# A change to a kernel

A Trainium2 kernel in Tile for eight cores. Each change is traced through the code before it is run; then its result is given, and at the end why.

## The inputs

From the reference program:

~~~python
D_MODEL = 1024
BATCH = 1
SEQ = 256
DEPTH = 2
GRID_W = 64
CTX_LEN = 256
ROPE_THETA = 10000.0
NORM_EPS = 1e-6
NEG_INF = -1e30
Q_BLOCK = 128
HEAD_DIM = 64
A_HEADS = 8
A_KV_HEADS = 2
B_HEADS = 8
B_KV_HEADS = 2
WINDOW = 128
A_Q_W = A_HEADS * HEAD_DIM
A_KV_W = A_KV_HEADS * HEAD_DIM
B_Q_W = B_HEADS * HEAD_DIM
B_KV_W = B_KV_HEADS * HEAD_DIM
EVEN_WIDTHS = (A_Q_W, A_KV_W, A_KV_W, B_Q_W, B_KV_W, B_KV_W)
EVEN_IN_W = sum(EVEN_WIDTHS)
EVEN_OUT_W = (A_HEADS + B_HEADS) * HEAD_DIM
C_HEADS = 8
C_Q_LORA = 384
C_KV_LORA = 256
C_NOPE = 128
C_ROPE = 64
C_V = 128
C_IN_W = C_Q_LORA + C_KV_LORA + C_ROPE
PEER_HEADS = 8
PEER_KEYS = 128
PEER_EXPERTS = PEER_KEYS * PEER_KEYS
PEER_KEY_DIM = 256
PEER_TOPK = 16
PEER_BLOCK = 128
N_EVEN = (DEPTH + 1) // 2
N_ODD = DEPTH // 2
kernel_name = "hybrid_gqa_swa_mla_peer_prefix_dit"
~~~

## The kernel

This version passes the check below. Parts that the changes do not touch are left out, as marked.

~~~python
import numpy as np
import concourse.bass as bass
from concourse import mybir
from concourse.kernels.custom_comms.mesh import (
    tile_mesh_allgather_device,
    tile_mesh_alltoall_device,
    tile_mesh_einops_device,
    tile_mesh_reducescatter_device,
)
BF = mybir.dt.bfloat16
F16 = mybir.dt.float16
F32 = mybir.dt.float32
# ... lines 13 to 16 left out
AX = mybir.AxisListType
# ... lines 18 to 34 left out
def _rope():
# ... lines 36 to 42 left out
    S = np.repeat(s, 2, axis=1)
# ... lines 44 to 55 left out
def kernel(tc, ins, outs):
    nc = tc.nc
    V, S, P, T, G = nc.vector, nc.scalar, nc.gpsimd, nc.tensor, nc.gpsimd
    sp = nc.sync
    pid = sp.partition_id()
# ... lines 61 to 76 left out
    for qt in range(2):
# ... lines 78 to 81 left out
    d_rope = nc.inline_tensor(rope_np.reshape(256, 128), name="c_rope")
    d_ropo = nc.inline_tensor(rope_own.reshape(512, 128), name="c_ropo")
    d_pc = nc.inline_tensor(pc, name="c_pc")
# ... lines 85 to 102 left out
    ):
        def acc(shape, dt=F32):
            return pacc.tile(shape, dt, name="acc")
        def mm(shape, dt=F32):
            return pmm.tile(shape, dt, name="mm")
        def tr(shape, dt=F32):
            return ptr.tile(shape, dt, name="tr")
        def after(inst, prev):
            tc.add_manual_dep(inst.ins, prev.ins.name, mybir.DependencyInfo(mybir.DependencyClass.NoSync, mybir.DependencyReason.DATA), reason="engine order")
        class Chain:
            def __init__(self, eng):
                self._eng, self._prev = eng, None
            def __getattr__(self, nm):
                f = getattr(self._eng, nm)
                def call(*a, **kw):
                    r = f(*a, **kw)
                    if self._prev is not None:
                        after(r, self._prev)
                    self._prev = r
                    return r
                return call
        fpool = tc.sbuf_pool(name="front", bufs=1, reuse_waits="tile")
        kp = fpool.__enter__()
        eps = cp.tile([128, 1], F32, name="eps")
        V.memset(eps[:], EPS)
        warm = cp.tile([128, 1], F32, name="warm")
        S.activation(warm[:], eps[:], ACT.Exp)
        idb = cp.tile([128, 128], BF, name="idb")
        idh = cp.tile([128, 128], F16, name="idh")
        idf = cp.tile([128, 128], F32, name="idf")
        pcs = cp.tile([128, 32], F32, name="pcs")
        vecs = cp.tile([37, 128], BF, name="vecs")
        vecb = cp.tile([96, 128], BF, name="vecb")
        cc = cp.tile([128, 2], BF, name="cc")
        sp.dma_start(out=cc[:, 0:1], in_=ins["c"][0].rearrange("(p o) -> p o", o=1))
        sp.dma_start(out=cc[:, 1:2], in_=ins["c_ctx"][:].rearrange("(p o) -> p o", o=1))
        modwa = wp.tile([128, 2048], BF, name="modwa", tag="tB1")
        sp.dma_start(out=modwa[:], in_=ins["mod_w"][0, :, 0:2048])
# ... lines 141 to 151 stand in the diff
        V.tensor_scalar(e1[:], e1[:], 1.0, None, op0=ALU.add)
        V.reciprocal(e1[:], e1[:])
        V.tensor_tensor(e1[:], e1[:], cc[:], op=ALU.mult)
        sl = cp.tile([128, 2, 2], F16, name="sl")
        V.tensor_copy(sl[:, 0], e1[:])
        V.tensor_tensor(sl[:, 1], e1[:], sl[:, 0], op=ALU.subtract)
        def mods_part(mw, n, tag):
            ps = tr([128, n, 2, 2])
            for b in range(n):
                T.matmul(ps[:, b].rearrange("p a b -> p (a b)"), lhsT=mw[:, b * 128 : (b + 1) * 128], rhs=sl[:].rearrange("p a b -> p (a b)"), start=True, stop=True)
            ms = cp.tile([128, n, 2], F32, name="ms" + tag)
            V.tensor_reduce(ms[:], ps[:].rearrange("p b h s -> p b s h"), axis=AX.X, op=ALU.add)
            return ms
        def mods_gather(ms, n, tag):
            mg = kp.tile([128, 8, 2 * n if n == 16 else 96], F32, name="mg" + tag, tag="mga" if n == 16 else "mgb")
            mg = mg[:, :, 0 : 2 * n]
            tile_mesh_allgather_device(tc, mg, ms[:].rearrange("p a b -> p (a b)"), "R p f -> S p R f", replica_groups=GROUPS)
            return mg
        def mods_sum(dst, mg, n, b0, E):
            E.tensor_reduce(dst, mg.rearrange("p r (b s) -> p b s r", s=2), axis=AX.X, op=ALU.add)
            E.tensor_tensor(dst, dst, vb[:, b0 : b0 + n].unsqueeze(2).to_broadcast([128, n, 2]), op=ALU.add)
        msa = mods_part(modwa, 16, "a")
        mga = mods_gather(msa, 16, "a")
        win = kp.tile([128, 8, 256], BF, name="win")
        cb = (pid // 4) * 768
        w0 = ins["even_w_in"][0]
        S_off = [(cb + (pid % 4) * 128, 0, 128), (cb + 512 + ((pid % 4) // 2) * 64, 128, 64), (cb + 640 + ((pid % 4) // 2) * 64, 192, 64)]
        V.tensor_copy(win[0:1, 0, 0:1], msa[0:1, 0, 0:1])
        for off, dst, n in S_off:
            sp.dma_start(
                out=win[:, :, dst : dst + n],
                in_=w0[:, bass.ds(off, n)].rearrange("(k p) n -> p k n", p=128),
            )
        V.tensor_copy(xs[0:1, 2, 0:1], msa[0:1, 0, 0:1])
        sp.dma_start(out=xs[:, 2:4, :], in_=ins["ctx"][0].rearrange("(t p) d -> p t d", p=128))
        modwb = wp.tile([128, 4096], BF, name="modwb", tag="tB0")
        V.tensor_copy(modwb[0:1, 0:1], msa[0:1, 0, 0:1])
# ... lines 189 to 206 stand in the diff
        ones = cp.tile([128, 1], F32, name="ones")
        V.memset(ones[:], 1.0)
        nhalf = cp.tile([128, 16], F32, name="nhalf")
        V.memset(nhalf[:], -0.5)
        def rstd(dst, ss, n, tag, prev=None):
            sh = list(ss.shape)
            t = st.tile(sh, F32, name="ln_" + tag)
            d = V.tensor_scalar(t[:], ss, 1.0 / n, EPS, op0=ALU.mult, op1=ALU.add)
            if prev is not None:
                after(d, prev)
            e = nhalf[0 : sh[0], :]
            if len(sh) == 3:
                e = e[:, 0 : sh[1] * sh[2]].rearrange("p (a b) -> p a b", a=sh[1])
            else:
                e = e[:, 0 : sh[1]]
            G.tensor_tensor(dst, t[:], e, op=ALU.pow)
        vcp = tr([128, 134], BF)
        T.transpose(vcp[:, 0:37], vecs[:], idb[0:37, 0:37])
        T.transpose(vcp[:, 38:134], vecb[:], idb[0:96, 0:96])
        vc = cp.tile([128, 37], F32, name="vc")
        V.tensor_copy(vc[:], vcp[:, 0:37])
        vb = cp.tile([128, 96], F32, name="vb")
        V.tensor_copy(vb[:], vcp[:, 38:134])
        mixn = lambda l: vc[:, 8 * l : 8 * l + 8]
        ffnn = lambda l: vc[:, 16 + 8 * l : 24 + 8 * l]
        def bc(ap, shape):
            return ap.to_broadcast(shape)
        def scaled(dst, m, g, E):
            E.tensor_scalar(dst, m, 1.0, None, op0=ALU.add)
            E.tensor_tensor(dst, dst, g.unsqueeze(2).to_broadcast([128, 8, 2]), op=ALU.mult)
        mv = [cp.tile([128, 48, 2], F32, name="mv%d" % l) for l in range(2)]
        am = [cp.tile([128, 8, 2], F32, name="am%d" % l) for l in range(2)]
        af = [cp.tile([128, 8, 2], F32, name="af%d" % l) for l in range(2)]
# ... lines 240 to 244 left out
        m0, m1 = mods_of(0), mods_of(1)
# ... lines 246 to 251 left out
        def load_u(l, gates, c0, E=None):
            raws = []
            for z, gate in enumerate(gates):
                i2 = c0 + z
                u = up.tile([128, 2, 1024], BF, name="u")
                if gate is not None:
                    (E or V).tensor_copy(u[0:1, 0, 0:1], gate)
                bulk(out=u[:], in_=ins["peer_u"][l, 256 * i2 : 256 * i2 + 256].rearrange("(i j) d -> j i d", j=128))
                raws.append(u)
            return raws
        def trans_u(u, vec, prev=None):
            ut = up.tile([128, 2, 8, 128], BF, name="u")
            for ii in range(2):
                p = tr([128, 8, 128], BF)
                for k in range(8):
                    tp = T.transpose(p[:, k, :], u[:, ii, k * 128 : (k + 1) * 128], idb[:])
                    if prev is not None and ii == 0 and k == 0:
                        after(tp, prev)
                if vec and ii:
                    V.tensor_copy(ut[:, ii], p[:])
                else:
                    S.copy(ut[:, ii], p[:])
            return ut
        def load_v(l, mg, gate=None):
            v = wp.tile([128, 16, 512], BF, name="v%d" % mg)
            if gate is not None:
                V.tensor_copy(v[0:1, 0, 0:1], gate)
            for i4 in range(2):
                bulk(out=v[:, 8 * i4 : 8 * i4 + 8, :], in_=ins["peer_v"][l, 1024 * i4 : 1024 * i4 + 1024, 512 * mg : 512 * mg + 512].rearrange("(i j) d -> j i d", j=128))
            return v
        def load_q(l):
            wq = wp.tile([128, 8, 256], BF, name="wq")
            bulk(out=wq[:], in_=ins["peer_w_query"][l].rearrange("(k p) n -> p k n", p=128))
            sk = wp.tile([128, 2, 128], BF, name="sk")
            bulk(out=sk[:], in_=ins["peer_sub_keys"][l, 0].rearrange("a n k -> n a k"))
            return wq, sk
        def trans_q(sk):
            kT = wp.tile([128, 2, 128], BF, name="kT")
            p = tr([128, 2, 128], BF)
            for a in range(2):
                T.transpose(p[:, a, :], sk[:, a, :], idb[:])
            V.tensor_copy(kT[:], p[:])
            return kT
        raw0 = load_u(0, [mga[0:1, 0, 0:1]] + [None] * 7, 0)
        uts0 = []
        xT = wp.tile([128, 8, 512], BF, name="xT", tag="tC")
        hT = wp.tile([128, 2, 8, 512], F16, name="hT", tag="tA")
        qacc = [acc([128, 256]) for _ in range(4)]
        def x_trans(s_, prev):
            for k4 in range(2):
                p = tr([128, 4, 256], BF)
                for kk in range(4):
                    for t in range(2):
                        k = 4 * k4 + kk
                        tp = T.transpose(p[:, kk, t * 128 : (t + 1) * 128], xs[:, 2 * s_ + t, k * 128 : (k + 1) * 128], idb[:])
                        if prev and kk == 0 and t == 0:
                            after(tp, prev[2])
                xo_ = xT[:, 4 * k4 : 4 * k4 + 4, 256 * s_ : 256 * s_ + 256]
                if k4:
                    ev = V.tensor_copy(xo_, p[:])
                else:
# ... lines 313 to 319 stand in the diff
                hi_ = S.activation(hT[:, 0, k, sl_], xT[:, k, sl_], ACT.Copy, scale=m0.am[:, k, s : s + 1])
                lo_ = V.scalar_tensor_tensor(hT[:, 1, k, sl_], xT[:, k, sl_], m0.am[:, k, s : s + 1], hT[:, 0, k, sl_], op0=ALU.mult, op1=ALU.subtract)
# ... lines 322 to 360 stand in the diff
            V.tensor_scalar(gt[:, i, :], gab[:, 2 * i, :], pcs[:, 1:2], 0.125 if i == 0 else 1.0, op0=ALU.mult, op1=ALU.mult)
            V.tensor_scalar(gg[:, i, :], gab[:, 2 * i + 1, :], pcs[:, 0:1], 0.125 if i == 0 else 1.0, op0=ALU.mult, op1=ALU.mult)
        V.tensor_tensor(gg[:], gg[:], gt[:], op=ALU.add)
        Cg = cp.tile([128, 2, 3, 64], F32, name="Cg")
        Sg = cp.tile([128, 2, 3, 64], F32, name="Sg")
        gx = cp.tile([128, 3, 64], F32, name="gx")
        for h in range(3):
            gh = gg[:, h // 2, :]
            V.tensor_copy(gx[:, h, :], gh)
            for t in range(2):
                V.tensor_tensor(Cg[:, t, h, :], rope[:, t, 0, :], gh, op=ALU.mult)
                V.tensor_tensor(Sg[:, t, h, 0::2], rope[:, t, 1, 0::2], gg[:, h // 2, 1::2], op=ALU.mult)
                V.tensor_tensor(Sg[:, t, h, 1::2], rope[:, t, 1, 1::2], gg[:, h // 2, 0::2], op=ALU.mult)
        snk = cp.tile([128, 2], F32, name="snk")
        sn16 = kp.tile([128, 2, 8], F32, name="sn16")
# ... lines 376 to 381 stand in the diff
        modw1 = wp.tile([128, 6144], BF, name="modw1", tag="tD")
        bulk(out=modw1[:], in_=ins["mod_w"][1])
        io8 = cp.tile([128, 128, 8], F16, name="io8")
# ... lines 385 to 479 stand in the diff
            for kt in range(4):
                for hl in range(2):
                    T.matmul(op[hs, 0:256], lhsT=vhl[:, hl, kt, :], rhs=pT[:, h, kt, :], start=(kt == 0 and hl == 0), stop=(kt == 3 and hl == 1))
            for kt in range(2):
                for hl in range(2):
                    T.matmul(op[hs, 256:512], lhsT=vhl[:, hl, 2 + kt, :], rhs=pT[:, h, 4 + kt, :], start=(kt == 0 and hl == 0), stop=(kt == 1 and hl == 1))
        osd = kp.tile([128, 8, 2, 64], F16, name="osd")
        opv = op[:].rearrange("p (s c t) -> p s c t", s=2, c=8)
        for s in range(2):
            sl_ = slice(32 * s, 32 * s + 32)
            S.copy(osd[:, :, 0, sl_], opv[:, s])
            V.tensor_tensor(osd[:, :, 1, sl_], opv[:, s], osd[:, :, 0, sl_], op=ALU.subtract)
        orc = kp.tile([128, 8, 128], F16, name="orc")
        tile_mesh_alltoall_device(tc, orc[:], osd[:].rearrange("p c h t -> p c (h t)"), replica_groups=GROUPS)
# ... lines 494 to 501 stand in the diff
                for hl in range(2):
                    T.matmul(att[:, m, :], lhsT=wout[:, r, m * 128 : (m + 1) * 128], rhs=orc[:, r, 64 * hl : 64 * hl + 64], start=(r == 0 and hl == 0), stop=(r == 7 and hl == 1))
        def gated_add(dst, x, g, y, nt):
            ns = g.shape[2]
            v = lambda a: a.rearrange("p k (s t) -> p k s t", s=ns)
            tmp = st.tile([128, 8, 64], F32, name="gtmp")
            tv = tmp[:, :, 0:nt]
            V.tensor_tensor(v(tv), v(y), g.unsqueeze(3).to_broadcast([128, 8, ns, nt // ns]), op=ALU.mult)
            V.tensor_tensor(dst, x, tv, op=ALU.add)
        def norm_mod(dst, x, a, b, nt, tag):
            ns = a.shape[2]
            v = lambda q: q.rearrange("p k (s t) -> p k s t", s=ns)
            bcs = lambda q: q.unsqueeze(3).to_broadcast([128, 8, ns, nt // ns])
            sqt = st.tile([128, 8, 64], F32, name="gtmp")
            sv = sqt[:, :, 0:nt]
            V.tensor_tensor(sv, x, x, op=ALU.mult)
            p = tr([64, 1])
            for k in range(8):
                T.matmul(p[0:nt, :], lhsT=sv[:, k, :], rhs=ones[:, 0:1], start=(k == 0), stop=(k == 7))
            hw = st.tile([128, 8, 64], F32, name="hw")
            hv = hw[:, :, 0:nt]
            V.tensor_tensor(v(hv), v(x), bcs(a), op=ALU.mult)
            rs = st.tile([64, 1], F32, name="rsn")
            rstd(rs[0:nt, :], p[0:nt, :], 1024, "n%d" % nt)
            rp = tr([128, 64])
            T.matmul(rp[:, 0:nt], lhsT=rs[0:nt, :].to_broadcast([nt, 128]), rhs=idf[0:nt, 0:nt], start=True, stop=True)
            V.tensor_tensor(hv, hv, rp[:, 0:nt].unsqueeze(1).to_broadcast([128, 8, nt]), op=ALU.mult)
            V.tensor_tensor(v(dst), v(hv), bcs(b), op=ALU.add)
            return hv
        def norm_low(dst, hv, hi, b, nt):
            ns = b.shape[2]
            v = lambda q: q.rearrange("p k (s t) -> p k s t", s=ns)
            V.tensor_tensor(hv, hv, hi, op=ALU.subtract)
            V.tensor_tensor(v(dst), v(hv), b.unsqueeze(3).to_broadcast([128, 8, ns, nt // ns]), op=ALU.add)
        x1 = st.tile([128, 8, 64], F32, name="x1")
        gated_add(x1[:], xst[:], m0.gm, att[:], 64)
        def peer(l, w, x, a, b, nt, hls):
            with tc.sbuf_pool(name="peer%d" % l, bufs=1, reuse_waits="tile") as kp:
                return peer_(kp, l, w, x, a, b, nt, hls)
        def peer_(kp, l, w, x, a, b, nt, hls):
            NT = 8 * nt
            ntt = nt // 16
            np_ = 2
            pw = nt // 2
            nt2 = ntt // 2
            n8 = 8 * nt
            w0 = n8
            h2s = kp.tile([128, 512], F16, name="h2s")
            h2v = h2s[:, 0:n8].rearrange("p (k t) -> p k t", k=8)
            hw = norm_mod(h2v, x, a, b, nt, "f%d" % l)
            h2a_ = wp.tile([128, 8 * 1024], F16, name="h2a", tag="tD")
            h2a = h2a_[:, 0 : 8 * w0].rearrange("p (r f) -> p r f", r=8)
            h2r = [h2a[:, :, 0:n8].rearrange("p r (k t) -> p r k t", k=8)]
            tile_mesh_allgather_device(tc, h2a, h2s[:, 0:w0], "R p f -> S p R f", replica_groups=GROUPS)
            if hls == 2:
                h2l = kp.tile([128, 512], F16, name="h2l")
                norm_low(h2l[:, 0:n8].rearrange("p (k t) -> p k t", k=8), hw, h2v, b, nt)
                h2b = h2a_[:, 8 * w0 : 8 * (w0 + n8)].rearrange("p (r f) -> p r f", r=8)
# ... lines 560 to 566 stand in the diff
                for p_ in range(2):
                    for k in range(8):
                        lastq = T.matmul(qps[p_][:, 0:NT], lhsT=w.wq[:, k, p_ * 128 : (p_ + 1) * 128], rhs=h2r[hl][:, :, k, :], start=(hl == 0 and k == 0), stop=(hl == hls - 1 and k == 7))
            for p_ in range(2):
                qo = [qT[:, z, p_, 0:NT].rearrange("p (g s q) -> p s g q", s=8, g=ntt) for z in range(2)]
                qi = qps[p_][:, 0:NT].rearrange("p (s g q) -> p s g q", s=8, g=ntt)
                S.copy(qo[0], qi)
                nc.vector.tensor_tensor(qo[1], qi, qo[0], op=ALU.subtract)
            sv = []
            for tt in range(ntt):
                if tt % nt2 == 0:
                    ps = (mm if tt == 0 else acc)([128, 2, 2, 128])
                for p_ in range(2):
                    for hl in range(2):
                        lt = qT[:, hl, p_, 128 * tt : 128 * tt + 128]
                        T.matmul(ps[:, tt % nt2, p_, :], lhsT=lt, rhs=w.kT[:, p_, :], start=(hl == 0), stop=(hl == 1))
                    sv.append(ps[:, tt % nt2, p_, :])
            V = Chain(nc.vector)
# ... lines 585 to 630 left out
                be = kp.tile([128, nt2, 16], F32, name="be")
# ... lines 632 to 656 left out
                tile_mesh_einops_device(tc, rcv[:], snd[:].rearrange("p t x k -> p (t x) k"), rearrange="R (S q) a k -> S q a R k", sizes={"S": 8}, replica_groups=GROUPS)
# ... lines 658 to 661 left out
            def spread(pt, rcv):
                ijg = kp.tile([128, 3, pw], F16, name="ijg%d" % pt)
                ps = tr([128, 3, pw], F16)
# ... lines 665 to 669 left out
            def gates(pt, ijg, pause, gpool=2):
                gs = wp.tile([128, 8, 16 * pw], F16, name="gs", tag="tB%d" % pt)
                gsv = gs[:].rearrange("p s (i t) -> p s i t", i=16)
                for g in range(pw // 8):
# ... lines 674 to 680 left out
                    for q4 in range(2):
                        ps = mm([128, 4, 128])
# ... lines 683 to 690 left out
            def experts(uord, eord, i0=0, i1=16):
                for i in range(i0, i1):
                    ps = acc([128, 512])
# ... lines 694 to 706 left out
            def down(pt, mg, vord):
# ... lines 708 to 716 left out
                for mi in range(4):
                    dst = ys[:, :, mi, pw * pt : pw * pt + pw]
                    src = pss[mi][:].rearrange("p (s t) -> p s t", s=8)
# ... lines 720 to 731 left out
            r1 = select(1, lambda: box.append(gates(0, spread(0, r0)[0], none)))
# ... lines 733 to 748 left out
            if l == 0:
                gsrc = g1[0:1, 0, 0, 0:1]
                nx_.mwin = wp.tile([128, 8, 704], BF, name="mwin", tag="tD")
                V.tensor_copy(nx_.mwin[0:1, 0, 0:1], gsrc)
                bulk(out=nx_.mwin[:], in_=ins["mla_w_in"][0].rearrange("(k p) n -> p k n", p=128))
                nx_.raw1 += load_u(1, [gsrc] * 3, 5, V)
                nx_.wuq = wp.tile([128, 3, 192], BF, name="wuq")
                bulk(out=nx_.wuq[:], in_=ins["mla_w_uq"][0].rearrange("(k p) n -> p k n", p=128))
                nx_.wukv = wp.tile([128, 2, 256], BF, name="wukv")
                bulk(out=nx_.wukv[:], in_=ins["mla_w_ukv"][0].rearrange("(k p) n -> p k n", p=128))
                nx_.w1 = K()
                nx_.w1.wq, nx_.sk1 = load_q(1)
            gate(1, g1)
            if l == 0:
                nx_.mwo = wp.tile([128, 8, 1024], BF, name="mwo", tag="tC")
                bulk(out=nx_.mwo[:], in_=ins["mla_w_out"][0].rearrange("(r p) n -> p r n", p=128))
            down(0, 1, {})
            down(1, 0, {})
            reduce(0)
            down(1, 1, {})
            reduce(1)
            return yr[:].rearrange("p g m t -> p (g m) t"), nx_
        mods_sum(mv[1][:], mgc, 48, 48, V)
        fpool.__exit__(None, None, None)
        w0_ = K()
        w0_.wq, w0_.kT, w0_.uts, w0_.v = wq0, kT0, uts0, vv0
        y0, mw = peer(0, w0_, x1[:], m0.af, m0.sf, 64, 2)
        scaled(am[1][:], mv[1][:, 8:16, :], mixn(1), G)
        scaled(af[1][:], mv[1][:, 32:40, :], ffnn(1), G)
        mw.w1.uts = [trans_u(mw.raw1[c], True, mw.vm) for c in range(3)]
        mw.w1.v = [load_v(1, mg, y0[0:1, 4, 0:1]) for mg in range(2)]
        x2 = st.tile([128, 8, 64], F32, name="x2", tag="xst")
        gated_add(x2[:], x1[:], m0.gf, y0, 64)
        mpool = tc.sbuf_pool(name="mla", bufs=1, reuse_waits="tile")
        kp = mpool.__enter__()
        mwin, wuq, wukv, mwo, raw1, w1_ = mw.mwin, mw.wuq, mw.wukv, mw.mwo, mw.raw1, mw.w1
        w1_.kT = trans_q(mw.sk1)
        ropo = cp.tile([64, 2, 64], F32, name="ropo")
        sp.dma_start(out=ropo[:], in_=d_ropo[bass.ds(pid * 64, 64), :].rearrange("p (c n) -> p c n", c=2))
        gm_ = cp.tile([128, 384], BF, name="gmla")
        for o_, nm_, n_ in ((0, "mla_q_nope_norm", 128), (128, "mla_q_rope_norm", 64), (192, "mla_k_nope_norm", 128), (320, "mla_k_rope_norm", 64)):
            sp.dma_start(out=gm_[:, o_ : o_ + n_], in_=ins[nm_][0:1, :].to_broadcast([128, n_]))
        scl = 192.0**-0.5
        gqs = cp.tile([128, 192], F32, name="gqs")
        V.tensor_scalar(gqs[:], gm_[:, 0:192], scl, None, op0=ALU.mult)
        gks = cp.tile([128, 192], F32, name="gks")
        V.tensor_copy(gks[:], gm_[:, 192:384])
        Cq = cp.tile([128, 2, 64], F32, name="Cq")
        Sq = cp.tile([128, 2, 64], F32, name="Sq")
        gpe = gqs[:, 128:192]
        for t in range(2):
            V.tensor_tensor(Cq[:, t], rope[:, t, 0, :], gpe, op=ALU.mult)
            V.tensor_tensor(Sq[:, t, 0::2], rope[:, t, 1, 0::2], gpe[:, 1::2], op=ALU.mult)
            V.tensor_tensor(Sq[:, t, 1::2], rope[:, t, 1, 1::2], gpe[:, 0::2], op=ALU.mult)
# ... lines 803 to 807 left out
        junk = kp.tile([128, 384], BF, name="junk")
# ... lines 809 to 832 left out
        ps = tr([128, 288], F16)
# ... lines 834 to 851 left out
        for qt in range(2):
# ... lines 853 to 858 left out
        for kt in range(4):
# ... lines 860 to 869 left out
        for qt in range(2):
# ... lines 871 to 878 left out
        for kt in range(4):
# ... lines 880 to 883 left out
        ps = tr([128, 2, 256], F16)
        for qt in range(2):
# ... lines 886 to 889 left out
        ps = tr([128, 512], F16)
        for kt in range(4):
# ... lines 892 to 897 left out
        for qt in range(2):
# ... lines 899 to 905 left out
            ps = tr([128, 4, 128], F16)
# ... lines 907 to 913 left out
        for kt in range(4):
# ... lines 915 to 939 left out
        sp.dma_start(out=out[0].rearrange("(r p) d -> p r d", r=8), in_=xg[:])
~~~

## The check

Each version is built for the chip and then run in the instruction-level simulator with its race detector on. The run must end, and the outputs must be finite and agree with the reference within bounds. A version can fail by a data race, a semaphore race, a deadlock, NaN or inf, wrong values, a read of memory that it has not written, or a refusal by the build. The simulator fills memory that was never written with NaN and refuses most reads of bytes that still belong to an earlier tile. Tile gives a tile its slot at its first write; tiles of one tag take their slots in the order in which the code first writes them, while other ready work may be reordered; a deadlock over slots is found when the kernel is built.

## Change 1, to the kernel above

~~~diff
--- before.py
+++ after.py
@@ -141,11 +141,19 @@
         sp.dma_start(out=idb[:], in_=d_idb[:, :])
         xs = wp.tile([128, 4, 1024], BF, name="xs", tag="tD")
         sp.dma_start(out=xs[:, 0:2, :], in_=ins["x"][0].rearrange("(t p) d -> p t d", p=128))
+        sp.dma_start(out=pcs[:], in_=d_pc[bass.ds(pid, 1), :].to_broadcast([128, 32]))
         S.dma_start(out=vecs[0:16, :], in_=ins["mix_norm"][:, :].rearrange("l (k p) -> (l k) p", p=128))
         S.dma_start(out=vecs[16:32, :], in_=ins["ffn_norm"][:, :].rearrange("l (k p) -> (l k) p", p=128))
         S.dma_start(out=vecb[:], in_=ins["mod_b"][:, :].rearrange("l (k p) -> (l k) p", p=128))
         S.dma_start(out=vecs[32:35, :], in_=ins["mla_q_a_norm"][:, :].rearrange("l (k p) -> (l k) p", p=128))
         S.dma_start(out=vecs[35:37, :], in_=ins["mla_kv_a_norm"][:, :].rearrange("l (k p) -> (l k) p", p=128))
+        rope = cp.tile([128, 2, 2, 64], F32, name="rope")
+        S.dma_start(out=rope[:], in_=d_rope[:, :].rearrange("(t p) (c n) -> p t c n", p=128, c=2))
+        gab = cp.tile([128, 4, 64], BF, name="gab")
+        for n_, nm in enumerate(["a_q_norm", "b_q_norm", "a_k_norm", "b_k_norm"]):
+            S.dma_start(out=gab[:, n_, :], in_=ins[nm][0:1, :].to_broadcast([128, 64]))
+        sink8 = cp.tile([128, 8], BF, name="sink8")
+        S.dma_start(out=sink8[:], in_=ins["b_sink"][0:1, :].to_broadcast([128, 8]))
         e1 = cp.tile([128, 2], F32, name="e1")
         V.tensor_scalar(e1[:], cc[:], -1.0, 80.0, op0=ALU.mult, op1=ALU.min)
         S.activation(e1[:], e1[:], ACT.Exp)
@@ -189,18 +197,10 @@
         sp.dma_start(out=modwb[:], in_=ins["mod_w"][0, :, 2048:6144])
         sp.dma_start(out=idf[:], in_=d_idf[:, :])
         sp.dma_start(out=idh[:], in_=d_idh[:, :])
-        sp.dma_start(out=pcs[:], in_=d_pc[bass.ds(pid, 1), :].to_broadcast([128, 32]))
-        rope = cp.tile([128, 2, 2, 64], F32, name="rope")
-        sp.dma_start(out=rope[:], in_=d_rope[:, :].rearrange("(t p) (c n) -> p t c n", p=128, c=2))
         sel = kp.tile([4, 2, 128], F32, name="sel")
         sp.dma_start(out=sel[:], in_=d_sel[:, :].rearrange("p (s n) -> p s n", s=2))
         mask = kp.tile([128, 2, 256], BF, name="mask")
         sp.dma_start(out=mask[:], in_=d_msk[bass.ds((pid // 4) * 128, 128), :].rearrange("p (t k) -> p t k", t=2))
-        gab = cp.tile([128, 4, 64], BF, name="gab")
-        for n_, nm in enumerate(["a_q_norm", "b_q_norm", "a_k_norm", "b_k_norm"]):
-            sp.dma_start(out=gab[:, n_, :], in_=ins[nm][0:1, :].to_broadcast([128, 64]))
-        sink8 = cp.tile([128, 8], BF, name="sink8")
-        sp.dma_start(out=sink8[:], in_=ins["b_sink"][0:1, :].to_broadcast([128, 8]))
         xo = kp.tile([64, 1024], BF, name="xo")
         sp.dma_start(out=xo[0:32, :], in_=ins["x"][0, bass.ds(pid * 32, 32), :])
         sp.dma_start(out=xo[32:64, :], in_=ins["ctx"][0, bass.ds(pid * 32, 32), :])
@@ -313,7 +313,7 @@
                     ev = S.copy(xo_, p[:])
                 if prev:
                     after(ev, prev[1 if k4 else 0])
-        def x_proj(s):
+        def x_proj(s, prev=None):
             out_ = []
             for k in range(8):
                 sl_ = slice(256 * s, 256 * s + 256)
@@ -322,39 +322,10 @@
                 for hl in range(2):
                     for t in range(2 * s, 2 * s + 2):
                         qm = T.matmul(qacc[t][:], lhsT=hT[:, hl, k, t * 128 : (t + 1) * 128], rhs=win[:, k, :], start=(hl == 0 and k == 0), stop=(hl == 1 and k == 7))
+                        if k == 0 and hl == 0 and prev is not None:
+                            after(qm, prev)
                 out_.append((hi_, lo_, qm))
             return out_
-        x_trans(0, None)
-        mods_sum(mv[0][:, 0:16, :], mga, 16, 0, V)
-        scaled(am[0][:], mv[0][:, 8:16, :], mixn(0), V)
-        pl = x_proj(0)
-        x_trans(1, pl[3])
-        msb = mods_part(modwb, 32, "b")
-        mgb = mods_gather(msb, 32, "b")
-        shl = kp.tile([128, 8, 4], F16, name="shl")
-        V.tensor_copy(shl[:, :, 0:2], m0.sm)
-        V.tensor_tensor(shl[:, :, 2:4], m0.sm, shl[:, :, 0:2], op=ALU.subtract)
-        sw4 = tr([4, 256])
-        for k in range(8):
-            sm_ = T.matmul(sw4[:], lhsT=shl[:, k, :], rhs=win[:, k, :], start=(k == 0), stop=(k == 7))
-            if k == 0:
-                after(sm_, pl[7][2])
-        sws = kp.tile([4, 256], F32, name="sws")
-        V.tensor_copy(sws[:], sw4[:])
-        swp = tr([128, 2, 256])
-        for s in range(2):
-            T.matmul(swp[:, s, :], lhsT=sel[:, s, :], rhs=sws[:], start=True, stop=True)
-        swb = kp.tile([128, 2, 256], F32, name="swb")
-        S.copy(swb[:], swp[:])
-        hi_, lo_, qm = x_proj(1)[7]
-        junk = kp.tile([128, 1024], BF, name="junk")
-        ss0 = kp.tile([128, 4], F32, name="ss0")
-        for t in range(4):
-            after(S.activation(junk[:], xs[:, t, :], ACT.Square, accum_out=ss0[:, t : t + 1]), hi_)
-        rs0 = kp.tile([128, 4], F32, name="rs0")
-        rstd(rs0[:], ss0[:], 1024, "a", lo_)
-        V = Chain(nc.vector)
-        V._prev = lo_
         gg = cp.tile([128, 2, 64], F32, name="gg")
         gt = kp.tile([128, 2, 64], F32, name="gt")
         for i in range(2):
@@ -376,6 +347,40 @@
         V.tensor_tensor(sn16[:], pcs[:, 2:18].rearrange("p (h j) -> p h j", h=2), sink8[:].unsqueeze(1).to_broadcast([128, 2, 8]), op=ALU.mult)
         V.tensor_reduce(snk[:], sn16[:], axis=AX.X, op=ALU.add)
         V.tensor_tensor(snk[:], snk[:], pcs[:, 18:20], op=ALU.add)
+        junk = kp.tile([128, 1024], BF, name="junk")
+        ss0 = kp.tile([128, 4], F32, name="ss0")
+        rs0 = kp.tile([128, 4], F32, name="rs0")
+        def stats(s, prev=None):
+            for t in range(2 * s, 2 * s + 2):
+                a_ = S.activation(junk[:], xs[:, t, :], ACT.Square, accum_out=ss0[:, t : t + 1])
+                if prev is not None:
+                    after(a_, prev)
+        x_trans(0, None)
+        stats(0)
+        mods_sum(mv[0][:, 0:16, :], mga, 16, 0, V)
+        scaled(am[0][:], mv[0][:, 8:16, :], mixn(0), V)
+        pl = x_proj(0)
+        x_trans(1, pl[3])
+        stats(1, pl[7][0])
+        rstd(rs0[:], ss0[:], 1024, "a")
+        msb = mods_part(modwb, 32, "b")
+        mgb = mods_gather(msb, 32, "b")
+        shl = kp.tile([128, 8, 4], F16, name="shl")
+        V.tensor_copy(shl[:, :, 0:2], m0.sm)
+        V.tensor_tensor(shl[:, :, 2:4], m0.sm, shl[:, :, 0:2], op=ALU.subtract)
+        sw4 = tr([4, 256])
+        for k in range(8):
+            sm_ = T.matmul(sw4[:], lhsT=shl[:, k, :], rhs=win[:, k, :], start=(k == 0), stop=(k == 7))
+            if k == 0:
+                after(sm_, pl[7][2])
+        sws = kp.tile([4, 256], F32, name="sws")
+        V.tensor_copy(sws[:], sw4[:])
+        swp = tr([128, 2, 256])
+        for s in range(2):
+            T.matmul(swp[:, s, :], lhsT=sel[:, s, :], rhs=sws[:], start=True, stop=True)
+        swb = kp.tile([128, 2, 256], F32, name="swb")
+        S.copy(swb[:], swp[:])
+        hi_, lo_, qm = x_proj(1)[7]
         V = nc.vector
         wout = wp.tile([128, 8, 1024], BF, name="wout", tag="tC")
         bulk(out=wout[:], in_=ins["even_w_out"][0].rearrange("(r p) n -> p r n", p=128))
@@ -385,95 +390,114 @@
         bulk(out=io8[:], in_=d_io8[:, :].rearrange("p (a b) -> p a b", b=8))
         wq0, sk0 = load_q(0)
         vv0 = [load_v(0, mg) for mg in range(2)]
+        V = Chain(nc.vector)
+        V._prev = lo_
         qkv = kp.tile([128, 4, 256], F32, name="qkv")
-        for t in range(4):
-            V.scalar_tensor_tensor(qkv[:, t, :], qacc[t][:], rs0[:, t : t + 1], swb[:, t // 2, :], op0=ALU.mult, op1=ALU.add)
         sq = kp.tile([128, 4, 192], F32, name="sq")
-        V.tensor_tensor(sq[:], qkv[:, :, 0:192], qkv[:, :, 0:192], op=ALU.mult)
         ssq = kp.tile([128, 4, 3], F32, name="ssq")
-        V.tensor_reduce(ssq[:], sq[:].rearrange("p t (h d) -> p t h d", d=64), axis=AX.X, op=ALU.add)
         rsk = kp.tile([128, 4], F32, name="rsk")
-        rstd(rsk[:], ssq[:, :, 2], 64, "b")
         rsq = kp.tile([128, 2, 4], F32, name="rsq")
-        rstd(rsq[:], ssq[:, :, 0:2].rearrange("p t h -> p h t"), 64, "e")
         r1 = kp.tile([128, 4, 3, 64], F32, name="r1", tag="sq")
         r2 = kp.tile([128, 2, 3, 64], F32, name="r2")
+        kn = kp.tile([128, 4, 2, 64], F32, name="kn")
+        vhl = kp.tile([128, 2, 4, 64], F16, name="vhl")
+        qkT = kp.tile([128, 2, 512], F32, name="qkT")
         qv = qkv[:, :, 0:192].rearrange("p t (h d) -> p t h d", d=64)
-        V.tensor_tensor(r1[:, 0:2], qv[:, 0:2], Cg[:], op=ALU.mult)
-        for t in range(2):
-            V.tensor_tensor(r2[:, t, :, 0::2], qv[:, t, :, 1::2], Sg[:, t, :, 0::2], op=ALU.mult)
-            V.tensor_tensor(r2[:, t, :, 1::2], qv[:, t, :, 0::2], Sg[:, t, :, 1::2], op=ALU.mult)
-            V.tensor_tensor(r1[:, 2 + t], qv[:, 2 + t], gx[:], op=ALU.mult)
-        V.tensor_tensor(r1[:, 0:2], r1[:, 0:2], r2[:], op=ALU.add)
-        kn = kp.tile([128, 4, 2, 64], F32, name="kn")
-        for d in range(2):
-            V.tensor_tensor(kn[:, :, d, :], r1[:, :, 2, :], rsk[:].unsqueeze(2).to_broadcast([128, 4, 64]), op=ALU.mult)
-        for c in range(5):
+        def heads(s):
+            ts_ = slice(2 * s, 2 * s + 2)
+            for t in range(2 * s, 2 * s + 2):
+                V.scalar_tensor_tensor(qkv[:, t, :], qacc[t][:], rs0[:, t : t + 1], swb[:, s, :], op0=ALU.mult, op1=ALU.add)
+            V.tensor_tensor(sq[:, ts_], qkv[:, ts_, 0:192], qkv[:, ts_, 0:192], op=ALU.mult)
+            V.tensor_reduce(ssq[:, ts_], sq[:, ts_].rearrange("p t (h d) -> p t h d", d=64), axis=AX.X, op=ALU.add)
+            rstd(rsk[:, ts_], ssq[:, ts_, 2], 64, "b")
+            rstd(rsq[:, :, ts_], ssq[:, ts_, 0:2].rearrange("p t h -> p h t"), 64, "e")
+            if s == 0:
+                V.tensor_tensor(r1[:, 0:2], qv[:, 0:2], Cg[:], op=ALU.mult)
+                for t in range(2):
+                    V.tensor_tensor(r2[:, t, :, 0::2], qv[:, t, :, 1::2], Sg[:, t, :, 0::2], op=ALU.mult)
+                    V.tensor_tensor(r2[:, t, :, 1::2], qv[:, t, :, 0::2], Sg[:, t, :, 1::2], op=ALU.mult)
+                V.tensor_tensor(r1[:, 0:2], r1[:, 0:2], r2[:], op=ALU.add)
+            else:
+                V.tensor_tensor(r1[:, 2:4], qv[:, 2:4], gx[:].unsqueeze(1).to_broadcast([128, 2, 3, 64]), op=ALU.mult)
+            V.tensor_copy(vhl[:, 0, ts_], qkv[:, ts_, 192:256])
+            for d in range(2):
+                V.tensor_tensor(kn[:, ts_, d, :], r1[:, ts_, 2, :], rsk[:, ts_].unsqueeze(2).to_broadcast([128, 2, 64]), op=ALU.mult)
+            for w in (1, 0):
+                p = tr([128, 256])
+                for t in range(2):
+                    tt = 2 * s + t
+                    T.transpose(p[:, t * 128 : (t + 1) * 128], (kn[:, tt] if w else r1[:, tt, 0:2, :]).rearrange("p a b -> p (a b)"), idf[:])
+                S.copy(qkT[:, w, 256 * s : 256 * s + 256], p[:])
+        heads(0)
+        for c in range(2):
             uts0.append(trans_u(raw0[c], False, qm))
-        vhl = kp.tile([128, 2, 4, 64], F16, name="vhl")
-        V.tensor_copy(vhl[:, 0], qkv[:, :, 192:256])
-        V.tensor_tensor(vhl[:, 1], qkv[:, :, 192:256], vhl[:, 0], op=ALU.subtract)
-        qkT = kp.tile([128, 2, 512], F32, name="qkT")
-        for w in range(2):
-            p = tr([128, 512])
-            for t in range(4):
-                T.transpose(p[:, t * 128 : (t + 1) * 128], (kn[:, t] if w else r1[:, t, 0:2, :]).rearrange("p a b -> p (a b)"), idf[:])
-            if w:
-                V.tensor_copy(qkT[:, w, :], p[:])
-            else:
-                S.copy(qkT[:, w, :], p[:])
-        xop = tr([128, 8, 64], BF)
-        for k in range(8):
-            T.transpose(xop[:, k, :], xo[:, k * 128 : (k + 1) * 128], idb[0:64, 0:64])
-        xst = st.tile([128, 8, 64], F32, name="xst")
-        V.tensor_copy(xst[:], xop[:])
+        heads(1)
+        nsk = kp.tile([128, 2], F32, name="nsk")
+        nc.vector.tensor_scalar(nsk[:], snk[:], -1.0, None, op0=ALU.mult)
         mx = kp.tile([128, 2, 4], F32, name="mx")
         nm = kp.tile([128, 2, 4], F32, name="nm")
         es = kp.tile([128, 2, 4], F32, name="es")
         zz = kp.tile([128, 2, 4], F32, name="zz")
         pr = wp.tile([128, 2, 4, 512], F16, name="pr", tag="tB0")
+        pT = wp.tile([128, 2, 6, 256], F16, name="pT", tag="tA")
+        units = [(h, u) for h in range(2) for u in range(3)]
         sps = {}
-        for h in range(2):
+        for h, u in units:
             hs = slice(64 * h, 64 * h + 64)
-            for qt in range(2):
-                p = acc([128, 512])
-                T.matmul(p[:], lhsT=qkT[hs, 0, qt * 128 : qt * 128 + 128], rhs=qkT[hs, 1, :], start=True, stop=False, skip_group_check=True)
-                T.matmul(p[:, 0:256], lhsT=idb[:], rhs=mask[:, qt, :], start=False, stop=True, skip_group_check=True)
-                V.reduce_max(mx[:, h, qt : qt + 1], p[:], axis=AX.X)
-                sps[h, qt] = p[:]
-            p = mm([128, 2, 256])
-            for qt in range(2):
-                T.matmul(p[:, qt, :], lhsT=qkT[hs, 0, 256 + qt * 128 : 384 + qt * 128], rhs=qkT[hs, 1, 256:512], start=True, stop=True)
-                sps[h, 2 + qt] = p[:, qt, :]
-            V.reduce_max(mx[:, h, 2:4], p[:], axis=AX.X)
-            sb = snk[:, h : h + 1].to_broadcast([128, 4])
-            V.tensor_tensor(mx[:, h], mx[:, h], rsq[:, h], op=ALU.mult)
-            V.tensor_tensor(mx[:, h], mx[:, h], sb, op=ALU.max)
-            V.tensor_scalar(nm[:, h], mx[:, h], -1.0, None, op0=ALU.mult)
-            V.tensor_tensor(es[:, h], sb, mx[:, h], op=ALU.subtract)
-            for qt in range(4):
-                n = 512 if qt < 2 else 256
-                S.activation(pr[:, h, qt, 0:n], sps[h, qt], ACT.Exp, bias=nm[:, h, qt : qt + 1], scale=rsq[:, h, qt : qt + 1], accum_out=zz[:, h, qt : qt + 1])
-            S.activation(es[:, h], es[:, h], ACT.Exp)
-            V.tensor_tensor(zz[:, h], zz[:, h], es[:, h], op=ALU.add)
-            V.reciprocal(zz[:, h], zz[:, h])
-        mods_sum(mv[0][:, 16:48, :], mgb, 32, 16, V)
-        scaled(af[0][:], mv[0][:, 32:40, :], ffnn(0), V)
-        pT = wp.tile([128, 2, 6, 256], F16, name="pT", tag="tA")
-        for h in range(2):
-            for qt in range(4):
-                n = 512 if qt < 2 else 256
-                V.tensor_scalar(pr[:, h, qt, 0:n], pr[:, h, qt, 0:n], zz[:, h, qt : qt + 1], None, op0=ALU.mult)
-                nk = n // 128
-                p = tr([128, 4, 128], F16)
+            if u < 2:
+                p = acc([128, 1, 512])
+                T.matmul(p[:, 0], lhsT=qkT[hs, 0, u * 128 : u * 128 + 128], rhs=qkT[hs, 1, :], start=True, stop=False, skip_group_check=True)
+                T.matmul(p[:, 0, 0:256], lhsT=idb[:], rhs=mask[:, u, :], start=False, stop=True, skip_group_check=True)
+            else:
+                p = mm([128, 2, 256])
+                for qt in range(2):
+                    T.matmul(p[:, qt, :], lhsT=qkT[hs, 0, 256 + qt * 128 : 384 + qt * 128], rhs=qkT[hs, 1, 256:512], start=True, stop=True)
+            sps[h, u] = p
+        def s_max(h, u):
+            p = sps[h, u]
+            q0, nq = (u, 1) if u < 2 else (2, 2)
+            V.tensor_reduce(mx[:, h, q0 : q0 + nq], p[:], axis=AX.X, op=ALU.max, negate=True)
+            for q in range(q0, q0 + nq):
+                V.tensor_scalar(nm[:, h, q : q + 1], mx[:, h, q : q + 1], rsq[:, h, q : q + 1], nsk[:, h : h + 1], op0=ALU.mult, op1=ALU.min)
+            for q in range(q0, q0 + nq):
+                S.activation(pr[:, h, q, 0 : p.shape[2]], p[:, q - q0, :], ACT.Exp, bias=nm[:, h, q : q + 1], scale=rsq[:, h, q : q + 1], accum_out=zz[:, h, q : q + 1])
+                S.activation(es[:, h, q : q + 1], snk[:, h : h + 1], ACT.Exp, bias=nm[:, h, q : q + 1])
+        def s_norm(h, u):
+            q0, nq = (u, 1) if u < 2 else (2, 2)
+            z = zz[:, h, q0 : q0 + nq]
+            V.tensor_tensor(z, z, es[:, h, q0 : q0 + nq], op=ALU.add)
+            V.reciprocal(z, z)
+            n = 512 if u < 2 else 256
+            nk = n // 128
+            for q in range(q0, q0 + nq):
+                V.tensor_scalar(pr[:, h, q, 0:n], pr[:, h, q, 0:n], zz[:, h, q : q + 1], None, op0=ALU.mult)
+            p = tr([128, 4, 128], F16)
+            for q in range(q0, q0 + nq):
                 for kt in range(nk):
-                    T.transpose(p[:, kt, :], pr[:, h, qt, kt * 128 : (kt + 1) * 128], idh[:])
-                k0 = 0 if qt < 2 else 4
-                dst = pT[:, h, k0 : k0 + nk, (qt % 2) * 128 : (qt % 2) * 128 + 128]
-                if qt % 2:
-                    V.tensor_copy(dst, p[:, 0:nk, :])
-                else:
-                    S.copy(dst, p[:, 0:nk, :])
+                    T.transpose(p[:, (q - q0) * 2 + kt, :], pr[:, h, q, kt * 128 : (kt + 1) * 128], idh[:])
+            return p
+        def s_evac(h, u, p):
+            if u < 2:
+                dst = pT[:, h, 0:4, 128 * u : 128 * u + 128]
+                src = p[:]
+            else:
+                dst = pT[:, h, 4:6, :].rearrange("p k (q t) -> p q k t", q=2)
+                src = p[:].rearrange("p (q k) t -> p q k t", q=2)
+            if u == 1:
+                V.tensor_copy(dst, src)
+            else:
+                S.copy(dst, src)
+        tps = {}
+        for i in range(8):
+            if i < 6:
+                s_max(*units[i])
+            if 1 <= i < 7:
+                tps[i - 1] = s_norm(*units[i - 1])
+            if i == 3:
+                V.tensor_tensor(vhl[:, 1], qkv[:, :, 192:256], vhl[:, 0], op=ALU.subtract)
+            if i >= 2:
+                s_evac(*units[i - 2], tps[i - 2])
+        V = nc.vector
         op = mm([128, 512])
         for h in range(2):
             hs = slice(64 * h, 64 * h + 64)
@@ -494,8 +518,15 @@
         msc = mods_part(modw1, 48, "c")
         mgc = mods_gather(msc, 48, "c")
         kT0 = trans_q(sk0)
-        for c in range(5, 7):
+        for c in range(2, 5):
             uts0.append(trans_u(raw0[c], True))
+        xop = tr([128, 8, 64], BF)
+        for k in range(8):
+            T.transpose(xop[:, k, :], xo[:, k * 128 : (k + 1) * 128], idb[0:64, 0:64])
+        xst = st.tile([128, 8, 64], F32, name="xst")
+        V.tensor_copy(xst[:], xop[:])
+        mods_sum(mv[0][:, 16:48, :], mgb, 32, 16, V)
+        scaled(af[0][:], mv[0][:, 32:40, :], ffnn(0), V)
         att = mm([128, 8, 64])
         for m in range(8):
             for r in range(8):
@@ -560,7 +591,8 @@
                 tile_mesh_allgather_device(tc, h2b, h2l[:, 0:n8], "R p f -> S p R f", replica_groups=GROUPS)
                 h2r.append(h2b.rearrange("p r (k t) -> p r k t", k=8))
             if l == 0:
-                uts0.append(trans_u(raw0[7], True))
+                for c in range(5, 8):
+                    uts0.append(trans_u(raw0[c], True))
             qT = kp.tile([128, 2, 2, 512], F16, name="qTp")
             qps = [mm([128, 512]) for _ in range(2)]
             for hl in range(hls):
~~~

### Trace

1. Hunks, in order.
   - Hunk 1 moves the loads of `pcs`, `rope`, `gab` and `sink8` earlier. `pcs` stays on `sp`; the others go to `S`.
   - Hunk 2 deletes the old loads.
   - Hunk 3 adds `prev` to `x_proj`.
   - Hunk 4 removes the x/shift/statistics block, and hunk 5 re-adds it after the gain tables with `stats(s)` split in two.
   - Hunk 6 turns the q/k/v work into `heads(s)` and the softmax into a six-unit pipeline. It touches pool `front` (`sq`, `ssq`, `r1`, `kn`, `qkT`, `vhl`), tags tB0 and tA, and the acc, mm and tr PSUM tiles.
   - Hunk 7 moves `xop`, `xst` and the mods of layer 0. Hunk 8 moves three `trans_u` calls into `peer_`.

2. Hunks 1 and 2: does each moved name have a writer before its first read? `pcs` is written by `sp.dma_start(out=pcs[:], ...)`, before the gain block reads `pcs[:, 1:2]`. `rope`, `gab` and `sink8` are written on the `S` queue before `Cg`, `gt` and `sn16` read them. Tile supplies the semaphores for DMA to vector, so the change of queue loses no order. DMA issued from ACT is plain HWDGE with no cast: BF into BF for `gab` and `sink8`, F32 for `rope`.

3. Hunk 3: `x_proj(s, prev=None)` is called as `x_proj(0)` and `x_proj(1)`, so the added `after(qm, prev)` never executes. This hunk changes nothing.

4. Hunks 4 and 5: is anything used before it exists? `x_trans(1, pl[3])` follows `pl = x_proj(0)`. `stats(1, pl[7][0])` uses `hi_` of k=7. `rstd(rs0[:], ss0[:], 1024, "a")` comes after columns 0,1 (`stats(0)`) and 2,3 (`stats(1)`) are written. `hi_, lo_, qm = x_proj(1)[7]` precedes `V._prev = lo_`. Every `after` points backward in the code. `gx`, `Cg` and `Sg` are built by plain `nc.vector` before `heads`. Nothing is read early here.

5. Hunk 6, arithmetic of the softmax: is the sign right? `tensor_reduce(..., op=ALU.max, negate=True)` leaves -max. `nm` = min(-max*rsq, -snk), with `nsk` = -snk, so `nm` = -max(max*rsq, snk), as before. `rsq` is positive. `es` = exp(snk + nm), the earlier sink term. `zz` is accumulated per q and increased by `es` before the reciprocal. The values agree.

6. Transpose indices. For u=0 and u=1, nk=4 and q-q0=0, giving slots 0..3. For u=2, nk=2, q=2 gives 0,1 and q=3 gives 2,3. `s_evac` then writes `pT[:, h, 4:6, :]` viewed as p q k t, from p (q k) t; the shapes are [128,2,2,128] on both sides. F16 transposes into F16 PSUM tiles have unit steps and even runs, which is the form the Trainium skill's PSUM page says lands each element at its own address.

7. The pipeline's tr tiles: i=0 does `s_max` only; i=1 adds `s_norm(units[0])`; i=2 does `s_norm(units[1])`, then `s_evac` of unit 0; i=7 evacuates unit 5. At most two are live together. The tr buffer count is in left-out lines. Neither acc nor mm has an evident backward need: four acc score tiles follow the four `qacc`, all of which are read in `heads` before the scores.

8. Hunk 6, the single-buffer tiles split over two calls of `heads`. The pool is `tc.sbuf_pool(name="front", bufs=1, reuse_waits="tile")`. The kept lines are `sq = kp.tile([128, 4, 192], F32, name="sq")` and `r1 = kp.tile([128, 4, 3, 64], F32, name="r1", tag="sq")`. Both carry tag `sq`, and both need 4*192*4 = 3072 bytes per partition, so they occupy one slot in turn. Before the change, all uses of `sq` (one multiply, one reduce) came ahead of the first write of `r1`. Does that still hold?

9. First trip, s=0: `V.tensor_tensor(sq[:, ts_], ...)` with `ts_` = 0:2 is `sq`'s first write, so `sq` takes the slot. `V.tensor_reduce(ssq[:, ts_], sq[:, ts_]...)` reads it. Then `V.tensor_tensor(r1[:, 0:2], qv[:, 0:2], Cg[:], op=ALU.mult)` is `r1`'s first write, and `r1` needs the slot.

10. Last trip, s=1: the same two lines write and read `sq[:, 2:4]`, through the same tile object. The tile is made once, outside `heads`. So `sq` still has accessors that stand after `r1`'s first write in the code. A tile's release depends on all its accessors, so `sq`'s slot is not free until the s=1 reduce is done. `r1`'s first write waits on that release.

11. Can the s=1 accesses run ahead and break the loop? `V = Chain(nc.vector)` is in force for all of `heads`, and each call executes `after(r, self._prev)`. The s=1 multiply into `sq[:, 2:4]` is thus ordered behind the s=0 write of `r1[:, 0:2]`, on the same engine. So `r1[:, 0:2]` waits for the release of `sq`, the release waits for the s=1 `sq` reduce, and that waits by the chain for `r1[:, 0:2]`. This is a cycle. It does not depend on timing or on any left-out line.

12. Could the scheduler hand the slot over early instead, so that the s=1 access of `sq` meets `r1`'s bytes? `r1` is read in both trips (`r1[:, ts_, 2, :]`, and `r1[:, tt, 0:2, :]`), so a shared slot would lose data. With the release tied to all accessors that path is closed, and the cycle stands.

13. Other tiles in `heads`: `ssq`, `rsk`, `rsq`, `r2`, `kn`, `vhl` and `qkT` show no shared tag in the printed lines. `pr` (tB0) follows `modwb`, whose last reader is `mods_part(modwb, 32, "b")`. `pT` (tA) follows `hT`, last read in `x_proj(1)`. Neither adds a cycle.

14. Hunks 7 and 8: `xst` is written before `gated_add(x1[:], xst[:], ...)`. `mv[0][:, 16:48]` is summed before `m0.gm` is used there. `uts0` grows by c = 0,1, then 2..4, then 5..7, eight entries in order. The buffer count of `up` is in left-out lines.

15. Weighing: the cycle over tag `sq` is certain on every schedule and is met when slots are assigned, before any value exists. The forecast is that the build reports a deadlock between `r1`'s allocation and `sq`'s release.

Verdict before the run: it deadlocks (chance of passing: 4 in 100).

### Result

The version deadlocked.

~~~text
concourse.bass_interp.DeadlockException: Deadlock detected!
Tile r1_516 (needed by I-531, InstTensorTensor from kernel.py::118) is waiting for a slot of tag 'sq' of pool 'front' (bufs=1); all of that tag's slots are held by sq_512.
If the tiles on a line above must be live at the same time, raise bufs= for their tag or give some of them another tag.
Core 0, ins I-532, InstTensorTensor from kernel.py::118 deadlocked waiting for instruction I-531, InstTensorTensor from kernel.py::118 to start in instruction I-532
Core 0, ins I-533, InstTensorTensor from kernel.py::118 deadlocked waiting for instruction I-532, InstTensorTensor from kernel.py::118 to start in instruction I-533
Core 0, ins I-537, InstTensorCopy from kernel.py::
~~~

## Trying a fix

Steps 8 to 11 found it: `r1_516`, first written by I-531, waits for the one slot of tag `sq`, held by `sq_512`; chained I-532 and I-533 queue behind it. The message is then cut. Each half needs its own `sq` and `r1` tile, under separate tags.

~~~diff
--- before.py
+++ after.py
@@ -394,9 +394,7 @@
         V._prev = lo_
         qkv = kp.tile([128, 4, 256], F32, name="qkv")
-        sq = kp.tile([128, 4, 192], F32, name="sq")
         ssq = kp.tile([128, 4, 3], F32, name="ssq")
         rsk = kp.tile([128, 4], F32, name="rsk")
         rsq = kp.tile([128, 2, 4], F32, name="rsq")
-        r1 = kp.tile([128, 4, 3, 64], F32, name="r1", tag="sq")
         r2 = kp.tile([128, 2, 3, 64], F32, name="r2")
         kn = kp.tile([128, 4, 2, 64], F32, name="kn")
@@ -408,6 +406,8 @@
             for t in range(2 * s, 2 * s + 2):
                 V.scalar_tensor_tensor(qkv[:, t, :], qacc[t][:], rs0[:, t : t + 1], swb[:, s, :], op0=ALU.mult, op1=ALU.add)
-            V.tensor_tensor(sq[:, ts_], qkv[:, ts_, 0:192], qkv[:, ts_, 0:192], op=ALU.mult)
-            V.tensor_reduce(ssq[:, ts_], sq[:, ts_].rearrange("p t (h d) -> p t h d", d=64), axis=AX.X, op=ALU.add)
+            sq = kp.tile([128, 2, 192], F32, name="sq")
+            r1 = kp.tile([128, 2, 3, 64], F32, name="r1")
+            V.tensor_tensor(sq[:], qkv[:, ts_, 0:192], qkv[:, ts_, 0:192], op=ALU.mult)
+            V.tensor_reduce(ssq[:, ts_], sq[:].rearrange("p t (h d) -> p t h d", d=64), axis=AX.X, op=ALU.add)
             rstd(rsk[:, ts_], ssq[:, ts_, 2], 64, "b")
             rstd(rsq[:, :, ts_], ssq[:, ts_, 0:2].rearrange("p t h -> p h t"), 64, "e")
@@ -419,13 +419,13 @@
                 V.tensor_tensor(r1[:, 0:2], r1[:, 0:2], r2[:], op=ALU.add)
             else:
-                V.tensor_tensor(r1[:, 2:4], qv[:, 2:4], gx[:].unsqueeze(1).to_broadcast([128, 2, 3, 64]), op=ALU.mult)
+                V.tensor_tensor(r1[:], qv[:, 2:4], gx[:].unsqueeze(1).to_broadcast([128, 2, 3, 64]), op=ALU.mult)
             V.tensor_copy(vhl[:, 0, ts_], qkv[:, ts_, 192:256])
             for d in range(2):
-                V.tensor_tensor(kn[:, ts_, d, :], r1[:, ts_, 2, :], rsk[:, ts_].unsqueeze(2).to_broadcast([128, 2, 64]), op=ALU.mult)
+                V.tensor_tensor(kn[:, ts_, d, :], r1[:, :, 2, :], rsk[:, ts_].unsqueeze(2).to_broadcast([128, 2, 64]), op=ALU.mult)
             for w in (1, 0):
                 p = tr([128, 256])
                 for t in range(2):
                     tt = 2 * s + t
-                    T.transpose(p[:, t * 128 : (t + 1) * 128], (kn[:, tt] if w else r1[:, tt, 0:2, :]).rearrange("p a b -> p (a b)"), idf[:])
+                    T.transpose(p[:, t * 128 : (t + 1) * 128], (kn[:, tt] if w else r1[:, t, 0:2, :]).rearrange("p a b -> p (a b)"), idf[:])
                 S.copy(qkT[:, w, 256 * s : 256 * s + 256], p[:])
         heads(0)
~~~

Each half's `sq` ends at its reduce, and the second `r1` waits only for the first half's `kn` multiplies and transposes, all earlier in the code, so no cycle is left. Two slots of 1536 bytes replace one of 3072, so space should not grow. The deadlock ended the run early, so the reordered transposes, the left-out buffer counts and the new softmax values remain untested; these are the main risk. Chance of passing: 80 in 100.

The patched version passed the check.

The run confirms that the deadlock is gone and that the order and values pass; the version was not run on a chip. The patch cures the fault. "Each half needs its own `sq` and `r1` tile" overstates: one `r1` in its own slot leaves no cycle. With one slot for tag `r1`, the second half's first write of `r1` waits for the first half's last reads of its `r1`; a single four-row `r1` tile in its own slot would not need that wait. The hunks were not tested singly.

## Why change 1 failed

A tile's release depends on all its accessors, so a use that stands later in the code keeps a one-buffer slot held. Before the change, the one multiply and one reduce on `sq` both stood ahead of `r1`'s first write, so the shared slot passed over once.

On a chip. The build stops while the instructions are being ordered, so no program exists and nothing reaches a chip.

The trace in hindsight. Steps 8 to 11 decided it and hold. Recounted: `sq` and `r1` are each 4*192*4 = 3072 bytes, the two half tiles of the patched version 2*192*4 = 1536 bytes each, and `uts0` gets 2 + 3 + 3 = 8 entries. Step 1 is wrong in one detail that has no bearing on the fault: `peer_` already held the call for `raw0[7]`, so hunk 8 brings only two more `trans_u` calls into it, not three. Step 12 is wrong that a shared slot would lose data: `sq[:, 2:4]` covers just the bytes of `r1[:, 2:4]`, which are written only after the s=1 reduce has read `sq`, and `r1[:, 0:2]` lies elsewhere. The cycle comes from the release of the whole tile, not from values that would clash. Step 2's "BF into BF" rests on input dtypes that are not printed, step 7 leaves the tr count to left-out lines, and step 14 leaves `m0.gm` and the buffer count of `up` there. The patched version passed with them as they stand.

To carry over. When a run-once block is split into a helper called per half, check each pair of tiles that shares a one-slot tag: if the first is touched again in a later call after the second's first write, and some ordering, such as a manual engine order or a data dependence, forbids running that touch earlier, the slot wait closes a cycle.
